# A change to a kernel

A Trainium2 kernel in raw Bass. Each change is traced through the code before it is run; then its result is given, and at the end why.

## The inputs

From the reference program:

~~~python
D_MODEL = 1024
BATCH = 1
SEQ = 512
DEPTH = 1
HG_HEADS = 4
HG_DK = 128
HG_DV = 128
HG_WIDTH = HG_HEADS * HG_DK
HG_CHUNK = 64
DA_HEADS = 4
DA_HEAD = 64
DA_VDIM = 2 * DA_HEAD
DA_QK_WIDTH = DA_HEADS * 2 * DA_HEAD
DA_WIDTH = DA_HEADS * DA_VDIM
Q_BLOCK = 128
ROPE_THETA = 10000.0
N_GROUPS = 4
EXPERTS_PER_GROUP = 8
N_EXPERTS = N_GROUPS * EXPERTS_PER_GROUP
TOP_K = 2
D_FF_EXPERT = 512
MOE_BLOCK = 128
EPS = 1e-6
IN_COLS = 4 * HG_WIDTH + 2 * DA_QK_WIDTH + DA_WIDTH + 2 * D_MODEL
N_MEM = 256
RMS_EPS = 1e-6
RW_HEADS = 8
RW_HEAD_DIM = 64
RW_WIDTH = RW_HEADS * RW_HEAD_DIM
RW_DECAY_LORA = 64
RW_AAA_LORA = 64
RW_GATE_LORA = 128
RW_GN_EPS = 64e-5
DSA_HEADS = 8
DSA_HEAD_DIM = 64
DSA_WIDTH = DSA_HEADS * DSA_HEAD_DIM
DSA_KV_RANK = 128
IDX_HEADS = 4
IDX_DIM = 64
IDX_TOPK_MAX = 256
X_HEADS = 4
X_HEAD_DIM = 256
X_WIDTH = X_HEADS * X_HEAD_DIM
N_EXPERTS_2 = N_GROUPS * EXPERTS_PER_GROUP
TOP_K_INNER = 2
D_EXPERT = 512
MOE_BLOCK_2 = 256
RW_COLS = sum(RW_SIZES)
def setup_inputs(seed=0):
    out = dict(first_inputs(seed))
    for name, value in second_inputs(seed + 1).items():
        if name != "x":
            out[name + "_2"] = value
    return out
def setup_inputs(seed=0):
    import zlib
    import numpy as np
    out = dict(_drawn_inputs(seed))
    spreads = {}
    factors = {'rw_w2_2': 5.525,
     'rw_a0_2': 3.102,
     'rw_k_k_2': 4.039,
     'rw_k_a_2': 3.235,
     'rw_ln_w_2': 3.67,
     'rw_ln_b_2': 5.35,
     'kv_norm_2': 5.374,
     'b_gate_2': 8.0,
     'norm_cross_2': 6.153,
     'norm_mem_2': 7.185,
     'b_router_g_2': 50.6,
     'b_router_e_2': 31.152,
     'norm_final_2': 7.755,
     'norm_ffn_2': 8.0}
    for name, (base, spread) in spreads.items():
        noise = np.random.default_rng([zlib.crc32(name.encode()), seed]).standard_normal(out[name].shape)
        drawn = base * np.exp(spread * noise) if base else spread * noise
        out[name] = jnp.asarray(drawn.astype(out[name].dtype))
    for name, factor in factors.items():
        out[name] = (out[name] * factor).astype(out[name].dtype)
    return out
~~~

## The kernel

This version passes the check below. Parts that the changes do not touch are left out, as marked.

~~~python
import math
from contextlib import ExitStack
import numpy as np
import concourse.bass as bass
from concourse import mybir
F = mybir.dt.float32
I32 = mybir.dt.int32
I8 = mybir.dt.int8
A = mybir.AluOpType
AF = mybir.ActivationFunctionType
AX = mybir.AxisListType.X
ENGINES = ("s", "p", "a", "v", "g")
# ... lines 13 to 31 left out
    def wait_ge(self, sem, value):
        return None
# ... lines 34 to 36 left out
    def wait_ge(self, sem, value):
        if value > (self.seen.get(sem.name, 0) if sem is not None else 0):
            self.e.wait_ge(sem, value)
            self.seen[sem.name] = value
# ... lines 41 to 52 left out
class Flow:
# ... lines 54 to 57 left out
    def sem(self, eng):
        if eng not in self.sems:
            self.sems[eng] = self.book.ctx.enter_context(self.book.nc.semaphore(f"{self.name}_{eng}"))
# ... lines 61 to 67 left out
    def also(self, eng, *step):
        self.book.known[self.name, step] = eng, self.n[eng]
    def on(self, *step):
        assert not self.book.sure or (self.name, step) in self.book.known, (self.name, step)
        eng, value = self.book.known.get((self.name, step), (None, 0))
        return (self.sem(eng), value) if eng else (None, 0)
# ... lines 74 to 83 left out
        before = self.book.holder.get(i)
# ... lines 85 to 111 left out
    def on(self, label):
        return self.flow.on(label)
# ... lines 114 to 139 left out
def build(nc, ctx, t, out):
    def sb(name, shape, dt=F):
        return ctx.enter_context(nc.sbuf_tensor(name, shape, dt))
    X = sb("X", [128, NT, D])
    XT = sb("XT", [128, 8, T])
# ... lines 145 to 148 left out
    PC = sb("PC", [128, 128])
    ident = sb("ident", [128, 128])
# ... lines 151 to 185 left out
    W = Waits()
# ... lines 187 to 234 left out
            W.wait_ge(*c.on("nrm", "rs"))
            e.activation(m.xn[:, i, :], m.src[:, i, :], AF.Identity, scale=m.R.y[:, i:i + 1]).then_inc(*c.up("a", "xn", i))
    def norm_v(e, m):
        c = m.c
        for i in range(1, m.nt, 2):
            for f, step in m.ready(i):
                W.wait_ge(*f.on(*step))
            e.tensor_tensor_reduce(m.xn[:, i, :], m.src[:, i, :], m.src[:, i, :], 1.0, 0.0, A.mult, A.add, m.ss[:, i:i + 1]).then_inc(*c.up("v", "sq", i))
        for i in range(0, m.nt, 2):
            W.wait_ge(*c.on("sq", i))
        mean_rsq_v(e, c, m.R, "nrm", m.ss, 1.0 / D, 1e-6)
        for i in range(0, m.nt, 2):
            W.wait_ge(*c.on("nrm", "rs"))
            e.tensor_scalar(m.xn[:, i, :], m.src[:, i, :], m.R.y[:, i:i + 1], None, A.mult).then_inc(*c.up("v", "xn", i))
    def turn_p(e, m):
        c = m.c
        for k in range(8):
            b, free = c.take("xt", k)
            W.wait_ge(*free)
            for j in range(m.nt):
                W.wait_ge(*c.on("xn", j))
                i = e.transpose(b[:, j * 128:(j + 1) * 128], m.xn[:, j, k * 128:(k + 1) * 128], ident[:, :])
            i.then_inc(*c.up("p", "xt", k))
    def turn_a(e, m):
        c = m.c
        for k in range(0, 8, 2):
            W.wait_ge(*c.on("xt", k))
            copy_a(e, m.dst[:, k, :], c.at("xt", k)[:, 0:m.nt * 128], m.gain[:, k:k + 1]).then_inc(*c.up("a", "ev", "xt", k))
    def turn_v(e, m):
        c = m.c
        for k in range(1, 8, 2):
            W.wait_ge(*c.on("xt", k))
            copy_v(e, m.dst[:, k, :], c.at("xt", k)[:, 0:m.nt * 128], m.gain[:, k:k + 1]).then_inc(*c.up("v", "ev", "xt", k))
    def xt_ready(e, c):
        W.wait_ge(*c.on("ev", "xt", 6))
        W.wait_ge(*c.on("ev", "xt", 7))
    S = Flow(book, "set", range(8))
    n1 = Norm(S, X, NT, scv(8, 4, 2), XT, pcols("norm_mix", 8), lambda i: [(S, ("x", i))])
    def set_s(e):
        for tt in range(NT):
            e.dma_start(X[:, tt, :], t["x"][0, tt * 128:(tt + 1) * 128, :]).then_inc(*S.up(f"dx{tt}", "x", tt))
    def set_a(e):
        row = 0
        for name, n in PARAMS:
            v = t[name]
            if name == "rw_r_k_2":
                v = v.rearrange("l h n -> l (h n)")
            v = v.rearrange("l n -> (l n)") if len(v.shape) == 2 else v
            e.dma_start(PR[row:row + n, :], v.rearrange("(a b) -> a b", b=128)).then_inc(*S.up("drows", "rows"))
            row += n
        norm_a(e, n1)
        W.wait_ge(*S.on("pc"))
        turn_a(e, n1)
    def set_g(e):
        tmpm = SC[:, 10, 0:1024]
        m0, m16, m32 = tmpm[:, 0:128], tmpm[:, 256:384], tmpm[:, 384:512]
        u, w, lower = tmpm[:, 512:640], tmpm[:, 640:768], tmpm[:, 768:896]
        def sel(dst, src, pattern, op, fill, base, cm):
            W.wait_ge(*S.last("g"))
            e.affine_select(out=dst, in_=src, pattern=pattern, compare_op=op, fill=fill, base=base, channel_multiplier=cm).then_inc(*S.up("g"))
        def fill(dst, value):
            W.wait_ge(*S.last("g"))
            e.memset(dst, value).then_inc(*S.up("g"))
        def blocks(dst, size):
            v = dst.rearrange("p (a b) -> p a b", b=size)
            sel(v, ones[:, :].rearrange("p (a b) -> p a b", b=size), [[-size, 128 // size], [0, size]], A.is_ge, 0.0, 0, 1)
            sel(v, v, [[size, 128 // size], [0, size]], A.is_ge, 0.0, size - 1, -1)
        def iota(dst, pattern, base, cm):
            W.wait_ge(*S.last("g"))
            e.iota(dst, pattern, base=base, channel_multiplier=cm, allow_small_or_imprecise_dtypes=True).then_inc(*S.up("g"))
        def mul(dst, x, y, op):
            W.wait_ge(*S.last("g"))
            e.tensor_tensor(dst, x, y, op).then_inc(*S.up("g"))
        def band(i, tri, hi, lo):
            mul(u, tri, hi, A.mult)
            if lo is not None:
                mul(w, u, lo, A.mult)
                mul(u, u, w, A.subtract)
            W.wait_ge(*S.last("g"))
            e.tensor_copy(mband[:, i, :], u).then_inc(*S.up("g"))
# ... lines 315 to 320 stand in the diff
        fill(BO[:, :], 0.0)
        fill(BO[0:64, 0:64], 1.0)
        fill(BO[64:128, 64:128], 1.0)
        fill(CH[:, :], 1.0)
        fill(CH[:, :].rearrange("p (c j) -> p c j", j=64)[:, :, 0], 0.0)
        iota(iotf[:, :], [[1, 128]], 0, 0)
        iota(iotm[:, :], [[1, 8]], -8, 0)
        for k in range(2):
            iota(fval[:, k, :], [[256, NT]], k - 4 * T, 2)
        blocks(m16, 16)
        blocks(m32, 32)
        sel(lower, ones[:, :], [[-1, 128]], A.is_gt, 0.0, 0, 1)
        sel(m0, BO[:, :], [[1, 128]], A.is_ge, 0.0, 0, -1)
        W.wait_ge(*S.last("g"))
        e.tensor_copy(mk[:, 0, :], m0).then_inc(*S.up("g"))
        band(0, upper[:, :], m16, None)
        band(1, lower, m16, None)
        band(2, upper[:, :], m32, m16)
        band(3, lower, m32, m16)
        band(4, lower, BO[:, :], m32)
        band(5, upper[:, :], BO[:, :], None)
        S.also("g", "cst")
        e.dma_start(G64[:, 0, :], t["da_q_norm"].to_broadcast([128, 64])).then_inc(*S.up("dpar"))
        e.dma_start(G64[:, 1, :], t["da_k_norm"].to_broadcast([128, 64])).then_inc(*S.up("dpar"))
        e.dma_start(LAMP[:, :], t["da_lambda"].rearrange("l a b -> l (a b)").to_broadcast([128, 256])).then_inc(*S.up("dpar"))
        e.dma_start(ROPE[:, 0, :, :], t["rope_cos"].rearrange("(t p) n -> p t n", p=128)).then_inc(*S.up("dpar"))
        e.dma_start(ROPE[:, 1, :, :], t["rope_sin"].rearrange("(t p) n -> p t n", p=128)).then_inc(*S.up("dpar"))
        for b, (g, e_) in enumerate((("router_group", "router_expert"), ("router_g_2", "router_e_2"))):
            e.dma_start(RB[:, b, 0:4], t["b_" + g].to_broadcast([128, 4])).then_inc(*S.up("dpar"))
            e.dma_start(RB[:, b, 4:36], t["b_" + e_].to_broadcast([128, 32])).then_inc(*S.up("dpar"))
            e.dma_start(WR[:, b, :, 0:4], t["w_" + g][0].rearrange("(k p) n -> p k n", p=128)).then_inc(*S.up("dpar"))
# ... lines 352 to 366 stand in the diff
    hg_kt, hg_v, hg_o, hg_y = hg_k, hg_b, hg_q, hg_k
    hg_E = SC[:, 6, 0:1024].rearrange("p (t n) -> p t n", t=2)
    hg_S = scv(7, 4)
    hg_lb, hg_oml, hg_l1, hg_l2 = st(4), st(4), st(4), st(4)
    hg_ref, hg_end = st(32), st(32)
    hg_ss, hg_R, hg_g = st(16), Rsq(16), st(1)
    hg_ch = lambda x: x.rearrange("p h (c j) -> p (h c) j", j=64)
    hg_er, hg_ee = (x.rearrange("p (h c) -> p h c", h=4) for x in (hg_ref, hg_end))
    h3 = lambda x: x.rearrange("p (h n) -> p h n", h=4)
    def hg_p(e):
        c = HG
        xt_ready(e, S)
        W.wait_ge(*slots.on("hf"))
        for h in range(4):
            b, free = c.take("f", h)
            W.wait_ge(*free)
            proj(e, b[:, :], lambda k: w8("hf")[:, k, h * 128:(h + 1) * 128], lambda k: XT[:, k, :], 8).then_inc(*c.up("p", "f", h))
            yield
        c.also("p", "w", "hf")
        yield
        W.wait_ge(*slots.on("hq"))
        for h in range(4):
            b, free = c.take("q", h)
            W.wait_ge(*free)
            proj(e, b[:, :], lambda k: w8("hq")[:, k, h * 128:(h + 1) * 128], lambda k: XT[:, k, :], 8).then_inc(*c.up("p", "q", h))
            yield
        c.also("p", "w", "hq")
        W.wait_ge(*slots.on("hi"))
        for tt in range(NT):
            b, free = c.take("v", tt)
            W.wait_ge(*free)
            proj(e, b[:, :], lambda k: XT[:, k, tt * 128:(tt + 1) * 128], lambda k: w8("hi")[:, k, :], 8).then_inc(*c.up("p", "v", tt))
            yield
        c.also("p", "w", "hi")
        W.wait_ge(*slots.on("hog"))
        for tt in range(NT):
            b, free = c.take("g", tt)
            W.wait_ge(*free)
            proj(e, b[:, :], lambda k: XT[:, k, tt * 128:(tt + 1) * 128], lambda k: w8("hog")[:, k, :], 8).then_inc(*c.up("p", "g", tt))
            yield
        c.also("p", "w", "hog")
        yield
        for tt in range(NT):
            b, free = c.take("kt", tt)
            W.wait_ge(*free)
            W.wait_ge(*c.on("kr"))
            for h in range(4):
                i = e.transpose(b[:, h * 128:(h + 1) * 128], hg_kr[:, h, tt * 128:(tt + 1) * 128], ident[:, :])
            i.then_inc(*c.up("p", "kt", tt))
            yield
        for tt in range(NT):
            cs = slice(tt * 128, (tt + 1) * 128)
            b, free = c.take("s", tt)
            W.wait_ge(*free)
            W.wait_ge(*c.on("qr"))
            for h in range(4):
                i = mm(e, b[:, h * 128:(h + 1) * 128], hg_kr[:, h, cs], hg_qr[:, h, cs])
            i.then_inc(*c.up("p", "s", tt))
            yield
            scm = hg_S[:, tt % 2, :]
            for hb in range(2):
                n = 2 * tt + hb
                c0, p0 = n * 64, hb * 64
                if n < 7:
                    b, free = c.take("S", n)
                    W.wait_ge(*free)
                    W.wait_ge(*c.on("ev", "kt", NT - 1))
                    W.wait_ge(*c.on("ev", "kt", NT - 2))
                    W.wait_ge(*c.on("ev", "v", NT - 1))
                    W.wait_ge(*c.on("ev", "v", NT - 2))
                    for h in range(4):
                        hs = slice(h * 128, (h + 1) * 128)
                        i = mm(e, b[:, hs], hg_kt[p0:p0 + 64, tt, hs], hg_v[p0:p0 + 64, tt, hs])
                    i.then_inc(*c.up("p", "S", n))
                if hb == 0:
                    bo, free = c.take("o", tt)
                    W.wait_ge(*free)
                    W.wait_ge(*c.on("ev", "s", tt))
                    for h in range(4):
                        hs = slice(h * 128, (h + 1) * 128)
# ... lines 447 to 456 left out
        for h in range(4):
# ... lines 458 to 460 left out
            for j in range(NT):
                i = e.transpose(b[:, j * 128:(j + 1) * 128], hg_o[:, j, h * 128:(h + 1) * 128], ident[:, :])
# ... lines 463 to 521 left out
    def hg_v_(e):
        c = HG
        a0, a1 = pcols("hg_lb", 8)[:, 0:4], pcols("hg_lb", 8)[:, 4:8]
        W.wait_ge(*S.on("cst"))
# ... lines 526 to 604 left out
                    e.tensor_tensor(Mn, M, c.at("S", n)[:, :], A.add).then_inc(*c.up("v", "ev", "S", n))
# ... lines 606 to 633 left out
    def df_p(e):
        c = DF
        xt_ready(e, S)
        for n in ("q", "k"):
# ... lines 638 to 643 left out
            c.also("p", "w", "d" + n)
# ... lines 645 to 650 left out
        c.also("p", "w", "dv")
        for src, dst, n in DFS:
            for h in range(4):
# ... lines 654 to 656 left out
                for j in range(NT):
                    i = e.transpose(b[:, j * 128:(j + 1) * 128], src[:, j, h * 128:(h + 1) * 128], ident[:, :])
# ... lines 659 to 689 left out
    def df_v_(e):
# ... lines 691 to 733 left out
        for tt in range(NT):
# ... lines 735 to 739 left out
            if tt == 3:
                for n in range(NT):
                    rope(e, df_q, "q", n)
                c.also("v", "rope", "q")
# ... lines 744 to 753 left out
        for src, dst, n in DFS:
            for h in range(4):
# ... lines 756 to 758 left out
                if n == "q":
                    rope(e, df_k, "k", h)
                    if h == 3:
                        c.also("v", "rope", "k")
# ... lines 763 to 770 left out
    def dh_p(e):
# ... lines 772 to 776 left out
        for u in range(NU + 2):
# ... lines 778 to 785 left out
            if 1 <= u <= NU:
# ... lines 787 to 790 left out
                for j in range(qt + 1):
                    i = e.transpose(b[:, j * 128:(j + 1) * 128], dh_P(u - 1, 0)[:, j * 128:(j + 1) * 128], ident[:, :])
# ... lines 793 to 805 left out
        for h in range(4):
# ... lines 807 to 809 left out
            for j in range(NT):
                i = e.transpose(b[:, j * 128:(j + 1) * 128], df_o[:, j, h * 128:(h + 1) * 128], ident[:, :])
# ... lines 812 to 845 left out
    def dh_v(e):
        c = DH
        W.wait_ge(*S.on("cst"))
# ... lines 849 to 896 left out
    def out_p(e, c, src, labels, ready):
        for half in range(2):
# ... lines 899 to 906 left out
            c.also("p", "w", labels[half])
    def out_v(e, c, back, scale):
        for half in range(2):
            for tt in range(NT):
# ... lines 911 to 915 left out
                c.also("v", "X", half, tt)
                yield
            c.also("v", "half", half)
# ... lines 919 to 922 left out
    def gate_p(e, G):
        c = G.c
        xt_ready(e, G.xt)
        for n, (wg, wb, src, ready) in enumerate(G.branches):
            for d in range(8):
# ... lines 928 to 933 left out
                if j == 3:
                    c.also("p", "w", wg[d // 4])
# ... lines 936 to 942 left out
                if d == 7:
                    c.also("p", "w", wb)
# ... lines 945 to 1012 left out
    def moe(bi, before, ahead=None):
# ... lines 1014 to 1107 left out
        def turn_e(e, f, q, banks):
            for hf in range(2):
# ... lines 1110 to 1112 left out
                for j in range(4):
                    i = e.transpose(b[:, j * 128:(j + 1) * 128], XG[:, q % 2, :].rearrange("p (c k) -> p k c", k=8)[:, 4 * hf + j, :], ident[:, :])
                i.then_inc(*f.up("p", "turn", q, hf))
        def up_p(e, f, q, banks, w):
            for j in range(2):
# ... lines 1118 to 1127 left out
                f.also("p", "up", q, j)
        def down_p(e, f, q, banks, w):
# ... lines 1130 to 1132 left out
            for j in range(4):
                i = e.transpose(b[:, j * 128:(j + 1) * 128], HD[:, q % 2, :].rearrange("p (c k) -> p k c", k=4)[:, j, :], ident[:, :])
# ... lines 1135 to 1144 left out
            f.also("p", "w", q, 2)
        def p(e):
            for k in range(8):
# ... lines 1148 to 1150 left out
                for j in range(NT):
                    i = e.transpose(b[:, j * 128:(j + 1) * 128], X[:, j, k * 128:(k + 1) * 128], ident[:, :])
# ... lines 1153 to 1163 left out
            for tt in range(NT):
                i = e.transpose(b[:, tt * 64:tt * 64 + 36], LT[:, tt * 128:(tt + 1) * 128], ident[0:36, 0:36])
# ... lines 1166 to 1259 left out
        def up_v(e, f, q, at):
# ... lines 1261 to 1263 left out
            f.also("v", "hd", q)
# ... lines 1265 to 1280 left out
        def v(e):
# ... lines 1282 to 1294 left out
            c.also("v", "ev", "lt")
# ... lines 1296 to 1402 left out
            for tt in range(NT):
# ... lines 1404 to 1407 left out
                c.also("v", "X", tt)
# ... lines 1409 to 1454 left out
    def n2_v(e):
        norm_v(e, n2)
# ... lines 1457 to 1510 left out
    def lx_p(e):
# ... lines 1512 to 1522 left out
        c.also("p", "w", "wl")
# ... lines 1524 to 1547 left out
    def lx_v(e):
# ... lines 1549 to 1560 left out
        c.also("v", "wi")
# ... lines 1562 to 1594 left out
    def rw_p(e, hf):
        c, h_ = RW[hf], halves[hf]
        xt_ready(e, N2)
        for pt in range(4):
            wv = slots.view(("rkv", pt))[:, 0:3072].rearrange("p (k n) -> p k n", k=8)
            W.wait_ge(*slots.on(("rkv", pt)))
            for n in range(3):
# ... lines 1602 to 1604 left out
                if n == 2:
                    c.also("p", "w", "rkv", pt)
# ... lines 1607 to 1624 left out
            for n, (s0, s1) in enumerate(((h_.al, h_.be), (h_.kR, h_.v))):
# ... lines 1626 to 1628 left out
                for m, src in enumerate((s0, s1)):
                    for j in range(2):
                        i = e.transpose(b[:, 256 * m + j * 128:256 * m + (j + 1) * 128], src[:, j * 128:(j + 1) * 128], ident[:, :])
# ... lines 1632 to 1635 left out
    def head_p(e, hf, pt, par):
# ... lines 1637 to 1733 left out
        c.also("p", "fin", *n_)
# ... lines 1735 to 1854 left out
    def head_v(e, hf, pt, par):
# ... lines 1856 to 1866 left out
        c.also("v", "m0", *n_)
        masked("s0", U[1], mband[:, 2:4, :], 0, 2)
        masked("s0", h_.L64, mband[:, 4:5, :], 1, 1)
        c.also("v", "ev", "s0", *n_)
        v4 = lambda x: x.rearrange("p (t n) -> p t n", n=128)
        W.wait_ge(*c.last("v"))
        e.tensor_tensor(v4(U[2]), v4(U[0]), ident[:, :].unsqueeze(1).to_broadcast([128, 4, 128]), A.add).then_inc(*c.up("v", "pq", *n_))
        yield
        for lev in range(4):
# ... lines 1876 to 1879 left out
            if lev == 0:
                masked("sa", h_.AkT, mband[:, 5:6, :], 0, 1)
                c.also("v", "ev", "sa", *n_)
            if lev == 1:
                masked("sr", h_.RbT, mk[:, 0:1, :], 0, 1)
                masked("sr", h_.RkT, mk[:, 0:1, :], 1, 1)
                c.also("v", "ev", "sr", *n_)
# ... lines 1887 to 1904 left out
    def rw_g(e, hf):
        c, h_ = RW[hf], halves[hf]
        for pt in range(4):
            for n in range(8):
                yield
            for par in range(2):
# ... lines 1911 to 1918 left out
                c.also("g", "zero", pt, par)
# ... lines 1920 to 1931 left out
    def tl_p(e):
# ... lines 1933 to 1958 left out
        for j in range(4):
# ... lines 1960 to 1962 left out
            for n in range(NT):
                i = e.transpose(b[:, n * 128:(n + 1) * 128], rw_Y0[:, n, j * 128:(j + 1) * 128], ident[:, :])
# ... lines 1965 to 2038 left out
    def ds_p(e):
# ... lines 2040 to 2061 left out
        for j in range(4):
            i = e.transpose(b[:, j * 128:(j + 1) * 128], ds_uk[:, j * 128:(j + 1) * 128], ident[:, :])
# ... lines 2064 to 2067 left out
        for j in range(4):
            i = e.transpose(b[:, j * 128:(j + 1) * 128], ds_ct[:, j, :], ident[:, :])
# ... lines 2070 to 2200 left out
    def dx_p(e):
# ... lines 2202 to 2211 left out
        for u in range(NX + 3):
# ... lines 2213 to 2221 left out
            if 1 <= u <= NX:
# ... lines 2223 to 2226 left out
                for j in range(qt + 1):
                    i = e.transpose(b[:, j * 128:(j + 1) * 128], dx_pb[(u - 1) % 4][:, j * 128:(j + 1) * 128], ident[:, :])
# ... lines 2229 to 2247 left out
        c.also("p", "fin")
# ... lines 2249 to 2341 left out
    def me_v(e):
        norm_v(e, me)
# ... lines 2344 to 2355 left out
    def cr_p(e):
        c = CR
        xt_ready(e, ME)
        for half in range(2):
# ... lines 2360 to 2364 left out
            c.also("p", "w", f"ck{half}")
        for half in range(2):
# ... lines 2367 to 2371 left out
            c.also("p", "w", f"cv{half}")
        turn_p(e, cr)
        xt_ready(e, c)
        for half in range(2):
# ... lines 2376 to 2380 left out
            c.also("p", "w", f"cq{half}")
# ... lines 2382 to 2386 left out
        for u in range(NC_ + 3):
# ... lines 2388 to 2394 left out
            if 2 <= u <= NC_ + 1:
# ... lines 2396 to 2398 left out
                for j in range(2):
                    i = e.transpose(b[:, j * 128:(j + 1) * 128], cr_pb[(u - 2) % 8][:, j * 128:(j + 1) * 128], ident[:, :])
# ... lines 2401 to 2446 left out
    def cr_v(e):
        c = CR
        norm_v(e, cr)
# ... lines 2450 to 2604 left out
~~~

## The check

Each version is built for the chip and then run in the instruction-level simulator with its race detector on. The run must end, and the outputs must be finite and agree with the reference within bounds. A version can fail by a data race, a semaphore race, a deadlock, NaN or inf, wrong values, a read of memory that it has not written, or a refusal by the build. The simulator fills memory that was never written with NaN and refuses most reads of bytes that still belong to an earlier tile.

## Change 1, to the kernel above

~~~diff
--- before.py
+++ after.py
@@ -315,6 +315,7 @@
         fill(ones[:, :], 1.0)
         fill(ident[:, :], 0.0)
         sel(ident[:, :], ident[:, :], [[-1, 128]], A.not_equal, 1.0, 0, 1)
+        S.also("g", "ident")
         sel(upper[:, :], ones[:, :], [[1, 128]], A.is_gt, 0.0, 0, -1)
         fill(diagm[:, :], 0.0)
         sel(diagm[:, :], diagm[:, :], [[-1, 128]], A.is_ge, NEG, 0, 1)
@@ -352,15 +353,17 @@
             e.dma_start(WR[:, b, :, 4:36], t["w_" + e_][0].rearrange("(k p) n -> p k n", p=128)).then_inc(*S.up("dpar", "par"))
     def set_p(e):
         b, free = S.take("pc")
-        W.wait_ge(*S.on("cst"))
+        W.wait_ge(*S.on("ident"))
         W.wait_ge(*S.on("rows"))
         e.transpose(b[:, 0:NPR], PR[0:NPR, :], ident[0:NPR, 0:NPR]).then_inc(*S.up("p", "pct"))
         turn_p(e, n1)
+        W.wait_ge(*S.on("cst"))
     def set_v(e):
+        norm_v(e, n1)
         W.wait_ge(*S.on("pct"))
         e.tensor_copy(PC[:, 0:NPR], S.at("pc")[:, 0:NPR]).then_inc(*S.up("v", "ev", "pc"))
         S.also("v", "pc")
-        norm_v(e, n1)
+        W.wait_ge(*S.on("pc"))
         turn_v(e, n1)
     HG = Flow(book, "hg", (0, 1, 2))
     hg_q, hg_k, hg_b, hg_qr, hg_kr, hg_og = (scv(i, 4) for i in range(6))
~~~

### Trace

1. Hunks in order.
   - `set_g`: label `("ident",)` on the `g` semaphore of flow `S`, after the second write to `ident`.
   - `set_p`: first wait goes from `cst` to `ident`; a `cst` wait is added after `turn_p`.
   - `set_v`: `norm_v` moves ahead of the `pct` wait and the PC copy; `W.wait_ge(*S.on("pc"))` is added before `turn_v`. No allocation changes.

2. Does the `ident` label cover every write to `ident`? The writers are `fill(ident[:, :], 0.0)` and `sel(ident[:, :], ident[:, :], ... A.not_equal, 1.0 ...)`. `also` stores `eng, self.n[eng]`, the count after that `sel`'s `S.up("g")`. Each helper first does `W.wait_ge(*S.last("g"))`, so GpSimd increments come one at a time, and reaching the count means both writes completed. The Trainium skill says consecutive Pool instructions do not synchronise the Q7 cores, but that a wait on the producer's completion semaphore does; that wait is here. None of the printed later `set_g` lines write `ident`. The fill of `ones` comes earlier still. Closed.

3. Does PE read another constant before its moved `cst` wait? The `pc` transpose reads `PR[0:NPR, :]`, guarded by `rows`, and `ident`. `turn_p` reads `m.xn` under `c.on("xn", j)` and `ident`. Neither touches `upper`, `BO` or `mband`. The closing wait then holds later PE work such as `hg_p` at the full `cst` count. Both waits use the same `g` semaphore with rising values, so the `seen` test emits the second. Closed.

4. Does the new order make a cycle? Flow `S` has `range(8)`; assuming rotation, `pc` takes bank 0, xt 0 to 6 take banks 1 to 7, and xt 7 takes bank 0 again. The allocator is left out, but the reuse wait would be `free` from `take`.
   - PE at k=0 needs xn 0 to 3. ACT produces 1 and 3 after `nrm rs`; VectorE produces 0 and 2 inside `norm_v`.
   - `norm_v` waits for x 1 and 3, then `sq` 0 and 2 from ACT; the printed waits name nothing from PE.
   - VectorE then waits for `pct`, which PE issued before `turn_p`, needing only `ident` and `rows`. It copies PC, freeing bank 0 for xt 7.
   - ACT runs `norm_a` before `W.wait_ge(*S.on("pc"))`, so squares and xn 1 and 3 do not need PC.
   - At k=3 PE is in bank 4 whether or not PC has been copied; at k=7 it waits for a copy that no xt evacuation precedes. No cycle.

5. Does `norm_v` now overlap `set_g` in memory? Formerly `pct` implied `cst`, so VectorE's norm followed every GpSimd constant. The mask scratch is `SC[:, 10, 0:1024]`. `xn` is `scv(8, 4, 2)`, four rows of 1024. `hg_q` and its fellows take one SC index each through `scv(i, 4)`, with four heads of 512, or 2048 floats; two indices, 8 and 9, hold 4096 floats, exactly `xn`. Index 10 lies outside. The body of `scv` is left out, but that size match supports this layout. `m.ss` and `R.y` are not named in `set_g`. The printed norm inputs are X, under `m.ready(i)`, and sums, under `sq`. The body of `mean_rsq_v` is left out; its printed arguments name no GpSimd constant.

6. Is PC safe for VectorE's gain? `copy_v(... m.gain[:, k:k + 1])` now directly follows the PC copy. The Trainium skill reports that a per-partition scalar operand just written by VectorE is read stale without a semaphore. The new wait uses `S.also("v", "pc")`, the count just after the copy's `up("v", "ev", "pc")`, so the copy has completed. ACT waits on the same label. First trip k=1, middle k=3, last k=7 all follow it.

7. Who relied on `pc` implying `cst`? ACT's `turn_a` reads only xt banks and PC. VectorE reaches `hg_v_` and meets `W.wait_ge(*S.on("cst"))`; `dh_v` waits too. ACT work fed by PE projections inherits PE's closing wait. A reuse of SC index 10 downstream of those projections is ordered the same way. The ACT body of HG is left out, so a direct constant read there cannot be examined.

8. Bank conflicts: VectorE reads bank 0 while PE writes bank 1 onward, and returns to bank 0 only through `free`. Different banks may be accessed together.

9. No printed line yields a fault. The riskiest access is `turn_v`'s PC gain straight after its write, closed by `W.wait_ge(*S.on("pc"))`; next is PE's early read of `ident`, closed by the label's position. The residue is the unseen `mean_rsq_v` and ACT bodies. Forecast: the version passes.

Verdict before the run: it passes the check (chance of passing: 90 in 100).

### Result

The version passed the check. It also gave the right result on a Trainium2 chip.

## Why change 1 passed

A near version failed with a data race:

~~~text
RaceCondition: Single-core race (core 0)
READ(PC) without proper synchronization with prior op WRITE(PC) which is DVE instruction #19, but this READ is only synchronized with DVE instructions through #18.
Prior Instruction I-3737 : DVE TensorCopy wait:S[set_p]>=1 out=[dt.float32@PC_set:[[128, 128], [1, 117]]] in=[dt.float32@ps0_set:[[512, 128], [1, 117]]]  update:S[set_v]++1
[cut]
~~~

From that version to this one:

~~~diff
--- before.py
+++ after.py
@@ -364,4 +364,5 @@
         e.tensor_copy(PC[:, 0:NPR], S.at("pc")[:, 0:NPR]).then_inc(*S.up("v", "ev", "pc"))
         S.also("v", "pc")
+        W.wait_ge(*S.on("pc"))
         turn_v(e, n1)
     HG = Flow(book, "hg", (0, 1, 2))
~~~

The weakest place is PC on VectorE. Before the change the copy into `PC[:, 0:NPR]` ran ahead of `norm_v`. `turn_v` waits on `c.on("xt", k)`, PE reaches that only after `c.on("xn", j)`, and the even `xn` counts on the same semaphore lay above the copy's count, so the xt wait covered the copy as well. Moving `norm_v` in front puts the last `xn` before the copy, and that cover is lost.

The added `W.wait_ge(*S.on("pc"))` restores it. `S.also("v", "pc")` stores the count just after the copy's `S.up("v", "ev", "pc")`, so every gain read in `turn_v` follows the finished copy.

The near version lacks only that line. Its message names the TensorCopy as DVE instruction #19, with `out` PC and `in` ps0_set, and says the read is synchronised only through #18. That is what a wait passing through `xn` would give. The part of the message that is shown does not print the reader; since the one added line stands on VectorE just before `turn_v`, likely it is the gain operand `m.gain[:, k:k + 1]` in `turn_v`'s first trip, k=1.

The deciding rule is on a skill page: VectorE program order does not make a same-engine read-after-write safe, and a [P,1] scalar just written is read stale without a semaphore. The message applies the same rule. The near version on the chip: not run.

The trace in hindsight. Step 6 decided it, naming the PC gain read and the wait that closes it. Recounted: pc in bank 0, xt 0 to 6 in banks 1 to 7, xt 7 back in bank 0, and k=3 in bank 4; two indices of 2048 floats hold 4096, which equals four rows of 1024. Step 4 assumed the rotation; the message's `ps0_set` supports its start. Steps 4, 5 and 7 rested partly on left-out lines: most of `norm_a`, `scv`, `mean_rsq_v` and the HG body on ACT. The pass settles those doubts for the simulator, and the right result on the chip agrees. Step 6 did not say that the xt wait had covered the copy in the old order; that is why the new line is needed.

To carry over. When a VectorE write is moved behind other work on that engine, check whether the waits before its VectorE readers still reach its count. A wait that goes through another engine covers only the VectorE instructions that engine had waited for, directly or through other engines.
